# A change to a kernel

A Trainium2 kernel in raw Bass. Each change is traced through the code before it is run; then its result is given, and at the end why.

## The inputs

From the reference program:

~~~python
D_MODEL = 1024
BATCH = 1
SEQ = 1024
DEPTH = 1
DEC_BATCH = 8
DEC_SEQ = 4
PAST_LEN = 2048
PAGE_SIZE = 128
H_A = 8
DH_A = 64
W_A = H_A * DH_A
Q_BLOCK = 128
H_B = 8
DH_B = 64
W_B = H_B * DH_B
DECAY_LORA = 64
AAA_LORA = 64
GATE_LORA = 128
GN_EPS = 64e-5
N_GROUPS = 4
EXPERTS_PER_GROUP = 8
N_EXPERTS = N_GROUPS * EXPERTS_PER_GROUP
TOP_K_IN_GROUP = 2
D_EXPERT = 256
ROUTE_BLOCK = 256
NORM_EPS = 1e-6
FOX_COLS = 3 * W_A + H_A
RW_COLS = 3 * W_B + DECAY_LORA + AAA_LORA + GATE_LORA
GATE_COLS = 2 * D_MODEL
IN_COLS = FOX_COLS + RW_COLS + GATE_COLS
FOX_SPLITS = (W_A, 2 * W_A, 3 * W_A)
RW_SPLITS = (W_B, 2 * W_B, 3 * W_B, 3 * W_B + DECAY_LORA, 3 * W_B + DECAY_LORA + AAA_LORA)
kernel_name = "fox_rwkv7_hier_moe_step"
~~~

The reference program's inputs, by name, type and shape:

~~~text
x_prompt: float32 [1, 1024, 1024]
x_sample: float32 [8, 4, 1024]
cache_k: float32 [1, 160, 128, 8, 64]
cache_v: float32 [1, 160, 128, 8, 64]
cache_logf: float32 [1, 160, 128, 8]
page_table: int32 [8, 16]
state_wkv: float32 [1, 8, 8, 64, 64]
state_shift: float32 [1, 8, 1792]
norm_mix: float32 [1, 1024]
w_in: float32 [1, 1024, 5384]
b_f: float32 [1, 8]
mu_rw: float32 [1, 1792]
w0: float32 [1, 512]
w2: float32 [1, 64, 512]
a0: float32 [1, 512]
a2: float32 [1, 64, 512]
g2: float32 [1, 128, 512]
k_k: float32 [1, 512]
k_a: float32 [1, 512]
r_k: float32 [1, 8, 64]
lnx_w: float32 [1, 512]
lnx_b: float32 [1, 512]
p_a: float32 [1, 512, 1024]
p_b: float32 [1, 512, 1024]
w_o: float32 [1, 1024, 1024]
norm_ffn: float32 [1, 1024]
w_grp: float32 [1, 1024, 4]
w_exp: float32 [1, 1024, 32]
we_gate: float32 [1, 32, 1024, 256]
we_up: float32 [1, 32, 1024, 256]
we_down: float32 [1, 32, 256, 1024]
norm_final: float32 [1024]
~~~

## The kernel

This version passes the check below. Parts that the changes do not touch are left out, as marked.

~~~python
from contextlib import ExitStack, contextmanager
from itertools import accumulate
import numpy as np
import concourse.bass as bass
from concourse import mybir
P = 128
D = 1024
KD = D // P
SEQ, NB, TS = 1024, 8, 4
NS = NB * TS
NT = SEQ + NS
TT = SEQ // P
NTT = TT + 1
H, DH, W = 8, 64, 512
HP = H // 2
PAST, PAGE = 2048, 128
NPG = PAST // PAGE
NE, GR, EPG, DE = 32, 4, 8, 256
R = 96
EARLY = 2
# ... lines 21 to 25 left out
GATE_N, GATE_RING = NT // 3, 3
SUB = 32
# ... lines 28 to 50 left out
X = mybir.AxisListType.X
# ... lines 52 to 54 left out
VEC_AT, _n = {}, 0
# ... lines 56 to 59 left out
def shape_constants():
# ... lines 61 to 71 left out
    row, key = np.arange(P), np.arange(NS)
# ... lines 73 to 90 left out
CONST_AT, _n = {}, 0
# ... lines 92 to 99 left out
        self.sem, self.n = sem, 0
    def done(self, ins):
        ins.then_inc(self.sem, 1)
        self.n = self.n + 1
# ... lines 104 to 108 left out
def build(nc, a, upto=99):
    with ExitStack() as ctx:
        e = Shared()
        e.nc, e.a, e.ctx = nc, a, ctx
        e.sems, spare = {}, []
        def sem(name):
            if name not in e.sems:
                e.sems[name] = spare.pop() if spare else nc.alloc_semaphore(name=name)
            return e.sems[name]
        e.sem = sem
        e.sb = lambda name, shape, dt=F32: ctx.enter_context(nc.sbuf_tensor(name, shape, dt))
# ... lines 120 to 127 left out
        e.ones = e.sb("ones", [P, SEQ])
# ... lines 129 to 145 left out
        e.order_d = dram("sorted_tokens", (NT, 4), I32)
# ... lines 147 to 151 left out
        for n, stage in enumerate(STAGES):
            if n <= upto:
                stage(e)
            if n + 1 < len(STAGES):
                done = list(e.sems.values())
                e.sems.clear()
                spare.extend(nc.alloc_semaphore(name=f"stage{n + 1}_{x}") for x in range(SEMAPHORES[n + 1]))
                nc.clear_and_free_semaphores(done)
@contextmanager
def memory(e):
    with ExitStack() as ctx:
        sb = lambda name, shape, dt=F32: ctx.enter_context(e.nc.sbuf_tensor(name, shape, dt))
        ps = lambda name, shape, dt=F32: ctx.enter_context(e.nc.psum_tensor(name, shape, dt))
# ... lines 165 to 182 left out
def stage_fox(e):
    nc, a, sem = e.nc, e.a, e.sem
    N3 = NT // 3
    st = e.steps["dve"]
# ... lines 187 to 215 left out
    with memory(e) as (sb, ps), nc.Block() as block:
# ... lines 217 to 219 left out
        table, index = sb("table", [P, NB * NPG], I32), sb("page_index", [P, NB * NPG], I32)
# ... lines 221 to 229 left out
        spare = v_tok[:].rearrange("p t n -> p (t n)")
# ... lines 231 to 245 left out
        stat = work[:, 10820:10836].rearrange("p (u s x) -> p u s x", u=2, s=2)
# ... lines 247 to 254 left out
        early = [(e.oaT.rearrange("p h n -> p (h n)")[:, NT:NT + 6 * W].rearrange("p (i n) -> p i n", n=W), 6),
# ... lines 256 to 296 left out
        def _(sp):
# ... lines 298 to 327 left out
            for t in range(NTT):
# ... lines 329 to 334 left out
                if t == 5:
                    sp.wait_ge(c_stored, 16)
                    for s in range(2):
                        sp.dma_start(ckb[:, 0, s], e.c_rows[s:s + 1, :].to_broadcast([P, SEQ])).then_inc(ck_loaded[0], 16)
# ... lines 339 to 347 left out
            for s in range(2):
                sp.dma_start(ckb[:, 1, s], e.c_rows[2 + s:3 + s, :].to_broadcast([P, SEQ])).then_inc(ck_loaded[1], 16)
# ... lines 350 to 362 left out
        def _(pool):
# ... lines 364 to 375 left out
            pool.dma_start(table[:], a["page_table"].to_broadcast([P, NB * NPG])).then_inc(table_loaded, 16)
# ... lines 377 to 384 left out
            pool.tensor_scalar(index[:], table[:], float(PAGE), e.c("token")[:, 0:1], ALU.mult, ALU.add).then_inc(index_set, 1)
# ... lines 386 to 406 left out
        def _(pe):
# ... lines 408 to 602 left out
            def values(g, n):
# ... lines 604 to 621 left out
            def slot(x):
# ... lines 623 to 641 left out
        def _(act):
# ... lines 643 to 674 left out
            act.activation(ex, ex, ACT.Ln, bias=e.ones[0:H, 0:1]).then_inc(ln_ready, 1)
            for t in range(1, NTT):
                keep_values(t)
            def weigh(u, s):
                p, t = UNITS_A[u]
                n, at = (t + 1) * P, (2 * p + s) * TT + t
                act.wait_ge(biased, 2 * u + s + 1)
                act.activation(prob[:, u % 2, s, 0:n], prob[:, u % 2, s, 0:n], ACT.Exp, scale=-1.0,
                               bias=stat[:, u % 2, s, 0:1], accum_out=e.sums[:, at:at + 1]).then_inc(exped, 1)
# ... lines 684 to 713 left out
        def _(dve):
            dve.memset(e.ones[:], 1.0).then_inc(ones_set, 1)
# ... lines 716 to 738 left out
            dve.tensor_copy(spread[0:NS, TT], rstd[0:NS, TT:NTT].to_broadcast([NS, P])).then_inc(spread_set, 1)
# ... lines 740 to 798 left out
            def bias(u, s):
# ... lines 800 to 808 left out
                dve.tensor_tensor_reduce(prob[:, u % 2, s, 0:n], score[s][:, 0:n], ckb[:, p % 2, s, 0:n], -0.125, 3.0e38,
                                         ALU.add, ALU.min, stat[:, u % 2, s, 0:1]).then_inc(biased, 1)
# ... lines 811 to 834 left out
            def keys(g, n):
# ... lines 836 to 848 left out
                if n == CHUNKS - 1:
# ... lines 850 to 856 left out
                    dve.tensor_reduce(stat_d[:, 9:10], stat_d[:, 0:9], X, ALU.min).then_inc(d_biased, 1)
            def values(g, n):
# ... lines 859 to 865 left out
            def slot(x):
# ... lines 867 to 888 left out
def stage_rwkv_front(e):
    nc, a, sem = e.nc, e.a, e.sem
# ... lines 891 to 912 left out
    st = e.steps["dve"]
# ... lines 914 to 918 left out
    with memory(e) as (sb, ps), nc.Block() as block:
# ... lines 920 to 923 left out
        t0, t2, t3, t4 = (sb(f"rw_t{n}", [P, NT]) for n in (0, 2, 3, 4))
# ... lines 925 to 935 left out
        def _(sp):
# ... lines 937 to 949 left out
            for n in range(3, len(ORDER) + GATES // 2):
                sp.wait_ge(made, 2 * (n - 1))
                sp.dma_start(w[:, n % 2], a["w_in"][8 + ORDER[n] if n < len(ORDER) else 22 + n - len(ORDER)]).then_inc(w_loaded[n % 2], 16)
                if n < 3 + NTT:
                    sp.dma_start(e.y2_d.rearrange("(u p x) (h d) -> u p (x h) d", p=P, x=2, h=2)[n - 3],
                                 e.const[:, 0:512].unsqueeze(1).to_broadcast([P, 4, 512])).then_inc(y2_filled, 16)
# ... lines 956 to 963 left out
            def store_gate(h):
                j, at = h // 2, slice(h % 2 * HN, h % 2 * HN + HN)
                sp.wait_ge(gate_kept, h + 1)
                sp.dma_start(e.gate_d[j, :, at], (t3, t0)[j][:, at]).then_inc(gate_stored, 16)
# ... lines 968 to 1055 left out
        def _(act):
            for u in range(NU):
# ... lines 1058 to 1064 left out
                if u in at_z:
# ... lines 1066 to 1069 left out
                    act.activation(quarters(t0[:]), banks, ACT.Sigmoid, bias=e.v("w0")[:, p:p + 1]).then_inc(sg, 1)
# ... lines 1071 to 1087 left out
                if u - 2 in at_s:
                    p = at_s[u - 2]
                    t1 = t1s[p % 2]
# ... lines 1091 to 1109 left out
        def _(dve):
# ... lines 1111 to 1132 left out
            spare = e.alpha[:, HP - 1], e.beta[:, HP - 1]
# ... lines 1134 to 1137 left out
            for p in range(HP):
                r, k = e.rho[:, p], e.gamma[:, p]
                t1 = t1s[p % 2]
# ... lines 1141 to 1157 left out
                dve.tensor_tensor(t1[:, m], t3[:, m], t0[:, m], ALU.subtract).then_inc(cum_ready, 1)
# ... lines 1159 to 1189 left out
def stage_rwkv_scan(e):
    nc, a, sem = e.nc, e.a, e.sem
# ... lines 1192 to 1203 left out
    with memory(e) as (sb, ps), nc.Block() as block:
# ... lines 1205 to 1210 left out
        stat = sb("gn_stat", [P, 4, HP])
        gw = sb("gate_w", [P, 2, KD, P])
        ring = sb("t_ring", [P, RING_T, 2, HP, C])
        blocks, spare = sb("t_blocks_sb", [P, SUB, SUB]), sb("t_spare", [P, SUB // 2, SUB])
# ... lines 1215 to 1234 left out
        def _(sp):
# ... lines 1236 to 1239 left out
            for n, (kind, x) in enumerate(UNITS):
# ... lines 1241 to 1247 left out
                row, r = (j if kind == "gate" else 2 * KD + j), n % GATE_RING
                sp.dma_start(e.gate_d[row, :, third * GATE_N:(third + 1) * GATE_N], gate[:, r]).then_inc(gate_stored[r], 16)
# ... lines 1250 to 1255 left out
        def _(pool):
# ... lines 1257 to 1264 left out
            def store_blocks(g):
# ... lines 1266 to 1269 left out
                for y in range(2):
                    pool.wait_ge(turned, 2 * g + y + 1)
                    for x, b, at in quarters:
                        pool.dma_start(to(1, x, b)[:, y * SUB // 2:(y + 1) * SUB // 2], spare[at]).then_inc(turned_stored, 16)
# ... lines 1274 to 1435 left out
        def _(act):
# ... lines 1437 to 1445 left out
            for c in range(NCH + 1):
# ... lines 1447 to 1463 left out
                if B:
                    act.wait_ge(q["gn_var"], m + 1)
                    act.activation(stat[:, 2], stat[:, 1], ACT.Sqrt, scale=1.0 / DH, bias=e.eps[:, 1:2]).then_inc(q["gn_root"], 1)
# ... lines 1467 to 1473 left out
        def _(dve):
# ... lines 1475 to 1477 left out
            def solve(g):
# ... lines 1479 to 1490 left out
                for y in range(2):
# ... lines 1492 to 1494 left out
                    dve.tensor_copy(spare[:], half).then_inc(turned, 1)
                    yield
            def mask_grams(c, b):
# ... lines 1498 to 1500 left out
                dve.tensor_tensor(rt[:, b].rearrange("p y k h n -> p (y k h) n"),
                                  grams_p[:].rearrange("p y k h x n -> p (y k h) x n")[:, :, 0],
                                  e.c("upper_diag").unsqueeze(1).to_broadcast([P, 8, C]), ALU.mult).then_inc(q["kept_g"], 1)
# ... lines 1504 to 1514 left out
            def centre(c):
                dve.wait_ge(q["made_o"], c + 1)
                dve.reduce_sum(stat[:, 0].rearrange("p (y h) -> p y h", y=2), o_p, X).then_inc(q["gn_sum"], 1)
# ... lines 1518 to 1523 left out
                dve.reduce_sum(stat[:, 1], sqr[:], X).then_inc(q["gn_var"], 1)
            def normalise(c):
                dve.wait_ge(q["gn_root"], c + 1)
                dve.reciprocal(stat[:, 3], stat[:, 2]).then_inc(q["gn_rec"], 1)
# ... lines 1528 to 1555 left out
def stage_mix(e):
    nc, a, sem = e.nc, e.a, e.sem
    st = e.steps["dve"]
# ... lines 1559 to 1567 left out
    next_loaded, table_zero, gain_loaded, table_set = (sem("wo_loaded"), sem("table_zero"), sem("rs_gain_loaded"),
# ... lines 1569 to 1585 left out
    with memory(e) as (sb, ps), nc.Block() as block:
        wa, wb = sb("mix_wa", [P, WA, HP, P]), sb("mix_wb", [P, KD, HP, P])
        gate = sb("mix_gate", [P, 2, NT])
        gain = sb("rs_gain", [P, HP, NT])
        part = sb("mix_part", [P, 2, HN])
        parts = sb("mix_sample_parts", [P, 512])
        empty = sb("empty", [P, NE * e.CAP // P * 4], I32)
        spare = e.xnT.rearrange("p k n -> p (k n)")
# ... lines 1594 to 1614 left out
        def _(sp):
            for r in range(2 * KD):
# ... lines 1617 to 1622 left out
                if r == 1:
                    sp.dma_start(state, a["state"]).then_inc(state_loaded, 16)
                    sp.dma_start(gain[:], e.gate_d[2 * KD:].rearrange("h p n -> p h n")).then_inc(gain_loaded, 16)
# ... lines 1626 to 1759 left out
        def _(act):
            def keep_parts(v):
# ... lines 1762 to 1764 left out
                act.copy(parts[:], parts_p[:]).then_inc(parts_kept, 1)
# ... lines 1766 to 1776 left out
        def _(dve):
# ... lines 1778 to 1827 left out
            def finish():
                dve.wait_ge(root, 1)
                dve.wait_ge(gain_loaded, 16)
# ... lines 1831 to 1860 left out
            for n in range(2 * KD):
                branch_a(n)
                if n in (4, 5, 6, 7):
                    p = n - 4
                    dve.wait_ge(gain_loaded, 16)
# ... lines 1866 to 1899 left out
            st.then(dve, dve.tensor_tensor(ps_s, gs[:, KD:], sp_bank[:, 1], ALU.mult))
            st.then(dve, dve.tensor_tensor(mixed_s, mixed_s, ps_s, ALU.add))
# ... lines 1902 to 1907 stand in the diff
    (at, P) for at in range(FIN_ROWS * (GR - 1), NT, P))
N_EARLY = 2 * (GR - 1)
BUFFER_OF = (0, 1, 2, 3, 4, 5, 0, 1, 6)
N_BUFFERS = 7
def stage_experts(e):
    nc, a, sem = e.nc, e.a, e.sem
    st = e.steps["dve"]
    NW, NG, TILES = 4, NE // 4, NE * R // P
    NL = NW - EARLY
    BATCHES = ((0, 4), (4, 7), (7, NTT))
# ... lines 1918 to 1921 left out
    x1_stored, h_turned, hT_ready, logits_made, logits_kept = (sem("x1_stored"), sem("h_turned"), sem("hT_ready"),
                                                              sem("logits_made"), sem("logits_kept"))
# ... lines 1924 to 1938 stand in the diff
    more = {n: sem(f"more_{n}") for n in ("ent gathered loaded turned hT_act hT_dve made_gu silu acted a_turned aT_ready "
                                          "made_y y_ready scattered go").split()}
    with memory(e) as (sb, ps), nc.Block() as block:
        wgu_early, wd_early = sb("wgu", [P, EARLY, KD, 2 * DE]), sb("wd", [P, EARLY, 2, D])
        wgu_late = e.late[:, 0:NL * KD * 2 * DE].rearrange("p (u k n) -> p u k n", u=NL, k=KD)
        wd_late = e.late[:, NL * KD * 2 * DE:NL * 6 * D].rearrange("p (u k n) -> p u k n", u=NL, k=2)
        wgu = [wgu_early[:, u] for u in range(EARLY)] + [wgu_late[:, u] for u in range(NL)]
        wd = [wd_early[:, u] for u in range(EARLY)] + [wd_late[:, u] for u in range(NL)]
        x = e.late[:, NL * 6 * D:(NL * 6 + NW) * D].rearrange("p (u n) -> p u n", u=NW)
        ent = sb("moe_ent", [P, TILES, 4], I32)
        wo, wr = e.wo, e.wr
        spare = e.obT[:].rearrange("p h n -> p (h n)")
        rhT = spare[:, 2 * D:4 * D].rearrange("p (b k n) -> p b k n", b=2, k=KD)
        y = spare[:, 0:NW * D].rearrange("p (u n) -> p u n", u=NW)
        junk = e.beside_x1[:, 0:D]
        first = e.beside_x1[:, D:2 * D].rearrange("p (c n) -> p c n", c=2)
        hT = e.beside_x1[:, 0:2 * D].rearrange("p (d k n) -> p d k n", d=2, k=KD)
        act_g, act = (e.beside_x1[:, 2 * D + b * 2 * DE:2 * D + (b + 1) * 2 * DE].rearrange("p (d n) -> p d n", d=2)
                      for b in range(2))
        over_x1 = e.x1.rearrange("p t d -> p (t d)")
        pairs_of = lambda v, n: [v[:, b * 2 * D:(b + 1) * 2 * D].rearrange("p (j d) -> p j d", j=2) for b in range(n)]
        fy = (pairs_of(over_x1, 4) + pairs_of(wgu_early[:, 0].rearrange("p k n -> p (k n)"), 2)
              + pairs_of(x.rearrange("p u n -> p (u n)"), 1))
        gain = over_x1[:, 8 * D:9 * D]
        aT = sb("moe_aT", [P, 2, 2, P])
        more_ent = sb("moe_more_ent", [R, 4], I32)
        fent = sb("final_ent", [P, len(FINALS), 4], I32)
        fstat = sb("final_stat", [P, 3, len(FINALS)])
        stat = sb("h_stat", [P, 3, NTT])
# ... lines 1968 to 1971 left out
        prev = sb("r_prev", [P, NTT + 1, NE])
        s = sb("r_small", [P, 16, NTT])
# ... lines 1974 to 1979 stand in the diff
        hp = ps("h_p", [P, 2, 512])
        lp = ps("lg_p", [P, 512])
        rp = ps("rank_p", [P, 512])
        turned_p = hp[:].rearrange("p c (k n) -> p (c k) n", n=P)
        yp, gu, ap = xp[0], [xp[1][:, b] for b in range(2)], lp
        weight = lambda t: ent[:, t, 2:3].bitcast(F32)
        scale = lambda t: ent[:, t, 3:4].bitcast(F32)
# ... lines 1987 to 1990 left out
        def gather_rows(pool, out, token, done):
            pool.indirect_dma_start(out=out, out_offset=None, in_=e.x1_d, in_offset=bass.IndirectOffsetOnAxis(ap=token, axis=0),
                                    bounds_check=NTT * P - 1, oob_is_err=False).then_inc(done, 16)
        def scatter_rows(pool, src, row, done):
            pool.indirect_dma_start(out=e.y2_d, out_offset=bass.IndirectOffsetOnAxis(ap=row, axis=0), in_=src, in_offset=None,
                                    bounds_check=2 * NTT * P - 1, oob_is_err=False).then_inc(done, 16)
        def gather_results(pool, i, b, done):
            n = FINALS[i][1]
            pool.indirect_dma_start(out=fy[b][0:n].rearrange("p j d -> p (j d)"), out_offset=None,
                                    in_=e.y2_d.rearrange("(t j) d -> t (j d)", j=2),
                                    in_offset=bass.IndirectOffsetOnAxis(ap=fent[0:n, i, 0:1], axis=0),
                                    bounds_check=NTT * P - 1, oob_is_err=False).then_inc(done, 16)
        def scatter_results(pool, i, b, done):
            n = FINALS[i][1]
            pool.indirect_dma_start(out=a["y"], out_offset=bass.IndirectOffsetOnAxis(ap=fent[0:n, i, 0:1], axis=0),
# ... lines 2006 to 2030 left out
        def high_half(eng, d, n, done):
            gain_t = e.v("norm_ffn")[:, half:].unsqueeze(2).to_broadcast([P, half, n])
# ... lines 2033 to 2038 left out
        def more_rounds(eng, body, repeat, first=lambda: None):
            eng.wait_ge(count_set, 1)
# ... lines 2041 to 2048 left out
        @block.sync
        def _(sp):
# ... lines 2051 to 2056 stand in the diff
            for t in range(NTT):
                sp.wait_ge(added, t + 1)
                sp.dma_start(e.x1_d[t * P:(t + 1) * P, :], e.x1[:, t]).then_inc(x1_stored, 16)
            for u in range(NL):
                sp.dma_start(wgu_late[:, u], a["we_gu"][EARLY + u]).then_inc(gu_loaded[EARLY + u], 16)
            for u in range(NL):
                sp.dma_start(wd_late[:, u], a["we_down"][EARLY + u]).then_inc(wd_loaded[EARLY + u], 16)
            table = e.table_d.rearrange("(g x c) k -> c x g k", x=4, c=e.CAP)
# ... lines 2065 to 2073 stand in the diff
                sp.dma_start(wd[u], a["we_down"][ex]).then_inc(wd_loaded[u], 16)
            for g in range(1, NG):
# ... lines 2076 to 2080 left out
                    load_down(u, 4 * g + u)
                if g == 1:
# ... lines 2083 to 2092 stand in the diff
                sp.wait_ge(made_y, t + 3)
                for u in range(2, 4):
                    load_down(u, 4 * g + u)
            def body(m, ex, r):
                sp.wait_ge(more["gathered"], 16 * m + 16)
                sp.dma_start(wgu[0], a["we_gu"][ds(ex, 1)].squeeze(0)).then_inc(more["loaded"], 16)
                sp.dma_start(wd[0], a["we_down"][ds(ex, 1)].squeeze(0)).then_inc(more["loaded"], 16)
            more_rounds(sp, body, lambda i: None)
# ... lines 2101 to 2119 stand in the diff
            for t in range(NTT):
                pool.indirect_dma_start(out=e.order_d, out_offset=bass.IndirectOffsetOnAxis(ap=place_of[:, t:t + 1], axis=0),
                                        in_=rent[:, t, 0], in_offset=None, bounds_check=NT - 1, oob_is_err=False).then_inc(ordered, 16)
# ... lines 2123 to 2132 left out
                scatter_results(pool, i, BUFFER_OF[i], f_stored[BUFFER_OF[i]])
            for t in range(TILES):
# ... lines 2135 to 2142 stand in the diff
                        load(i)
                    pool.wait_ge(made_gu, TILES - 2)
                    for i in range(4, N_EARLY):
# ... lines 2146 to 2150 left out
                scatter_rows(pool, y[:, t % NW], ent[:, t, 1:2], scattered[t % NW])
                if t + NW < TILES:
                    gather_rows(pool, x[:, t % NW], ent[:, t + NW, 0:1], gathered[t % NW])
            results_in(TILES)
            load(N_EARLY)
            load(N_EARLY + 1)
            load(N_EARLY + 2)
# ... lines 2158 to 2162 left out
            def body(m, ex, r):
                pool.dma_start(more_ent[:], e.table_d[ds(ex * e.CAP + r * R, R), :]).then_inc(more["ent"], 16)
                pool.wait_ge(more["ent"], 16 * m + 16)
                pool.sem_inc(more["go"], 1)
                gather_rows(pool, x[0:R, 0], more_ent[:, 0:1], more["gathered"])
# ... lines 2168 to 2180 left out
        def _(pe):
# ... lines 2182 to 2217 left out
            def rank(i):
                t0, t1 = BATCHES[i]
                at = slice(t0 * NE, t1 * NE)
                pe.wait_ge(m_ready, i + 1)
                pe.matmul(rp[:, at], e.c("before"), both[:, t0:t1].rearrange("p t e -> p (t e)"), start=True, stop=False)
                mm = pe.matmul(rp[:, at], e.ones[:, 0:P], prev[:, t0:t1].rearrange("p t e -> p (t e)"), start=False, stop=True)
# ... lines 2224 to 2229 stand in the diff
            out(1, 1)
            turn_rows(0)
# ... lines 2232 to 2236 left out
            for t in range(2, NTT):
# ... lines 2238 to 2241 left out
                    out(t + 1, 1)
                logits(t)
# ... lines 2244 to 2250 stand in the diff
                after(pe, hT_dve, t)
                turn_tokens(pe, x[:, t % NW], P, turned)
            def products(t, ks):
                for k in ks:
                    if k == 0:
# ... lines 2256 to 2258 left out
                        for u in sorted({u for _, _, u in PIECES[t % 3]}):
                            after(pe, gu_loaded[u], 16 * (t // 3 + (u >= EARLY)))
# ... lines 2261 to 2267 left out
            def result(t):
                pe.wait_ge(aT_ready, t + 1)
                after(pe, y_ready, t)
                for u in sorted({u for _, _, u in PIECES[t % 3]}):
# ... lines 2272 to 2278 stand in the diff
                    turned_act(t - 1)
                products(t, (2, 3))
# ... lines 2281 to 2288 left out
            def body(m, ex, r):
                pe.wait_ge(more["gathered"], 16 * m + 16)
# ... lines 2291 to 2303 left out
        def _(act_e):
            def exps(i):
                t0, t1 = BATCHES[i]
                act_e.wait_ge(r_exp_in, i + 1)
                act_e.activation(gd[:, t0:t1], gd[:, t0:t1], ACT.Exp).then_inc(r_exped, 1)
                act_e.wait_ge(r_exp2_in, i + 1)
                act_e.activation(s[:, 8, t0:t1], s[:, 7, t0:t1], ACT.Exp).then_inc(r_exped2, 1)
            act_e.wait_ge(first_made, 2)
            act_e.copy(first[:, 1], hp[:, 1]).then_inc(first_kept[1], 1)
            for t in range(NTT):
                act_e.wait_ge(added, t + 1)
                act_e.activation(junk, e.x1[:, t], ACT.Square, accum_out=stat[:, 0, t:t + 1]).then_inc(sq, 1)
                act_e.wait_ge(sq, t + 1)
                act_e.activation(stat[:, 1, t:t + 1], stat[:, 0, t:t + 1], ACT.Sqrt, scale=1.0 / D,
                                 bias=e.eps[:, 0:1]).then_inc(std, 1)
                for i, (_, t1) in enumerate(BATCHES):
                    if t == t1:
                        exps(i)
            exps(len(BATCHES) - 1)
            act_e.activation(x.rearrange("p u (x n) -> p (u x) n", n=P), e.c("ident").unsqueeze(1).to_broadcast([P, NW * KD, P]),
                             ACT.Copy, scale=0.0).then_inc(x_zero, 1)
            def low(t):
                act_e.wait_ge(turned, t + 1)
                after(act_e, made_gu, t - 1)
                low_half(act_e, t % 2, P, hT_act)
            def deviation(i, b, sums, squares, roots, k):
                n = FINALS[i][1]
                act_e.wait_ge(sums, k + 1)
                act_e.activation(fy[b][0:n, 1], fy[b][0:n, 0], ACT.Square, accum_out=fstat[0:n, 0, i:i + 1]).then_inc(squares, 1)
                act_e.wait_ge(squares, k + 1)
                act_e.activation(fstat[0:n, 1, i:i + 1], fstat[0:n, 0, i:i + 1], ACT.Sqrt, scale=1.0 / D,
                                 bias=e.eps[0:n, 2:3]).then_inc(roots, 1)
            low(0)
            for t in range(TILES):
                if t + 1 < TILES:
# ... lines 2339 to 2344 stand in the diff
                    deviation(1, BUFFER_OF[1], f_sum, f_sq, f_std, 1)
            for i in range(2, len(FINALS)):
                deviation(i, BUFFER_OF[i], f_sum, f_sq, f_std, i)
            def body(m, ex, r):
                act_e.wait_ge(more["turned"], m + 1)
                low_half(act_e, 0, R, more["hT_act"])
                act_e.wait_ge(more["made_gu"], m + 1)
                act_e.activation(act_g[0:R, 0], gu[0][0:R, 0:DE], ACT.Silu, scale=more_scale).then_inc(more["silu"], 1)
            more_rounds(act_e, body, lambda i: deviation(i, 0, again["sum"], again["sq"], again["std"], i))
        @block.vector
        def _(dve):
            do = lambda ins: st.then(dve, ins)
            for j in range(2):
# ... lines 2358 to 2363 stand in the diff
                dve.wait_ge(x_loaded[t // 3], 16)
                dve.wait_ge(made, t + 1)
                dve.tensor_tensor(e.x1[0:n, t], e.x1[0:n, t], xp[t % 2][0:n].rearrange("p c n -> p (c n)"),
                                  ALU.add).then_inc(added, 1)
            def norm(t):
                dve.wait_ge(h_turned, t + 1)
                dve.tensor_tensor(rhT[:, t % 2], turned_p, e.v("norm_ffn").unsqueeze(2).to_broadcast([P, KD, P]),
                                  ALU.mult).then_inc(hT_ready, 1)
                dve.wait_ge(std, t + 1)
                dve.reciprocal(stat[:, 2, t:t + 1], stat[:, 1, t:t + 1]).then_inc(rstd, 1)
            def keep_logits(t):
                dve.wait_ge(rstd, t + 1)
                dve.wait_ge(logits_made, t + 1)
                dve.tensor_scalar(lg[:, t], lp[:, 0:GR + NE], stat[:, 2, t:t + 1], None, ALU.mult).then_inc(logits_kept, 1)
            def choose_group(i):
                t0, t1 = BATCHES[i]
                n, b = t1 - t0, slice(t0, t1)
                G, E = lg[:, b, 0:GR], lg[:, b, GR:]
                w4 = lambda v: v.unsqueeze(2).to_broadcast([P, n, GR])
                by_group = lambda v: v.rearrange("p t (g k) -> p (t g) k", g=GR)
                wide = lambda v: v.rearrange("p t g -> p (t g)").unsqueeze(2).to_broadcast([P, n * GR, EPG])
                dve.wait_ge(logits_kept, t1)
                do(dve.reduce_max(s[:, 0, b], G, X))
                dve.tensor_tensor(gd[:, b], G, w4(s[:, 0, b]), ALU.subtract).then_inc(r_exp_in, 1)
                do(dve.tensor_tensor(eq[:, b], G, w4(s[:, 0, b]), ALU.is_equal))
                do(dve.scalar_tensor_tensor(eq[:, b], eq[:, b], -99.0, e.c("expert_id")[:, 0:GR].unsqueeze(1).to_broadcast([P, n, GR]),
                                            ALU.mult, ALU.add))
                do(dve.tensor_reduce(s[:, 1, b], eq[:, b], X, ALU.min))
                do(dve.tensor_tensor(ohg[:, b], eq[:, b], w4(s[:, 1, b]), ALU.is_equal))
                st.done(dve.tensor_scalar(bias4[:, b], ohg[:, b], -NEG, NEG, ALU.mult, ALU.add))
                do(dve.tensor_copy(el[:, b], E))
                do(dve.tensor_tensor(by_group(el[:, b]), by_group(el[:, b]), wide(ohg[:, b]), ALU.mult))
                do(dve.tensor_tensor(by_group(el[:, b]), by_group(el[:, b]), wide(bias4[:, b]), ALU.add))
            def first_largest(i, at, onehot):
                t0, t1 = BATCHES[i]
                n, b = t1 - t0, slice(t0, t1)
                w32 = lambda v: v.unsqueeze(2).to_broadcast([P, n, NE])
                do(dve.reduce_max(s[:, at, b], el[:, b], X))
                do(dve.tensor_tensor(cand[:, b], el[:, b], w32(s[:, at, b]), ALU.is_equal))
                do(dve.scalar_tensor_tensor(cand[:, b], cand[:, b], -99.0, e.c("expert_id").unsqueeze(1).to_broadcast([P, n, NE]),
                                            ALU.mult, ALU.add))
                do(dve.tensor_reduce(s[:, at + 1, b], cand[:, b], X, ALU.min))
                do(dve.tensor_tensor(onehot[:, b], cand[:, b], w32(s[:, at + 1, b]), ALU.is_equal))
            def choose_experts(i):
                t0, t1 = BATCHES[i]
                b = slice(t0, t1)
# ... lines 2410 to 2413 left out
                if t0 == 0:
# ... lines 2415 to 2418 left out
                for t in range(t0, t1):
                    do(dve.tensor_tensor(prev[:, t + 1], prev[:, t], both[:, t], ALU.add))
                dve.sem_inc(m_ready, 1)
            def weigh(i):
                b = slice(*BATCHES[i])
                dve.wait_ge(r_exped, i + 1)
                do(dve.reduce_sum(s[:, 2, b], gd[:, b], X))
                do(dve.reciprocal(s[:, 2, b], s[:, 2, b]))
                dve.wait_ge(r_exped2, i + 1)
                do(dve.tensor_scalar(s[:, 9, b], s[:, 8, b], 1.0, None, ALU.add))
                do(dve.reciprocal(s[:, 9, b], s[:, 9, b]))
# ... lines 2430 to 2443 stand in the diff
                    do(dve.tensor_tensor(s[:, 11 + j, b], s[:, 11 + j, b], s[:, at, b], ALU.add))
# ... lines 2445 to 2453 stand in the diff
                do(dve.reduce_sum(in_group, total[:, 0:NE].rearrange("p (g k) -> p g k", g=GR), X))
                do(dve.tensor_scalar(in_group, in_group, 0.5, None, ALU.mult))
                do(dve.tensor_tensor_scan(upto, e.ones[:, 0:GR], in_group, 0.0, ALU.mult, ALU.add))
                st.done(dve.tensor_tensor(begin, upto, in_group, ALU.subtract))
                do(dve.tensor_tensor(total[:, NE:NE + GR - 1], e.c("early_rows"), upto[:, 0:GR - 1], ALU.subtract))
                do(dve.reduce_max(total[:, NE + GR - 1:], total[:, 0:NE + GR - 1], X))
                dve.tensor_copy(e.count[:], total[0:1, NE + GR - 1:]).then_inc(count_set, 1)
                do(dve.reduce_sum(gd[:].rearrange("p t g -> p (t g)"), rp[:, 0:NTT * NE].rearrange("p (q k) -> p q k", k=EPG), X))
                do(dve.scalar_tensor_tensor(gd[:], gd[:], 0.5, begin.unsqueeze(1).to_broadcast([P, NTT, GR]), ALU.mult, ALU.add))
                do(dve.tensor_tensor(gd[:], gd[:], ohg[:], ALU.mult))
                do(dve.reduce_sum(s[:, 15], gd[:], X))
                do(dve.scalar_tensor_tensor(s[:, 15, 0:1], s[:, 15, 0:1], e.c("is_sample"), e.c("beyond"), ALU.mult, ALU.add))
                dve.tensor_copy(place_of[:], s[:, 15]).then_inc(order_ready, 1)
            dve.wait_ge(first_made, 1)
            dve.tensor_copy(first[:, 0], hp[:, 0]).then_inc(first_kept[0], 1)
            add(0)
            for t in range(NTT):
# ... lines 2471 to 2476 stand in the diff
                if t + 1 < NTT:
                    add(t + 1)
                keep_logits(t)
# ... lines 2480 to 2492 stand in the diff
                after(dve, made_gu, t - 1)
# ... lines 2494 to 2506 left out
            def finish(i, b, roots, inverses, outs, k):
# ... lines 2508 to 2511 left out
                dve.scalar_tensor_tensor(fy[b][0:n, 1], fy[b][0:n, 0], fstat[0:n, 2, i:i + 1], gain[0:n], ALU.mult,
# ... lines 2513 to 2516 left out
            for t in range(TILES):
# ... lines 2518 to 2522 left out
                    finish_tile(1)
# ... lines 2524 to 2529 stand in the diff
                if t == TILES - 2:
# ... lines 2531 to 2538 left out
            for i in range(2, N_EARLY):
# ... lines 2540 to 2561 left out
SEMAPHORES = (100, 33, 44, 44, 102)
STAGES = [stage_fox, stage_rwkv_front, stage_rwkv_scan,
          stage_mix, stage_experts]
def layout(inputs):
    f = {n: np.asarray(v) for n, v in inputs.items()}
    a = {}
    prompt, sample = f["x_prompt"].reshape(SEQ, D), f["x_sample"].reshape(NS, D)
    a["x"] = np.concatenate([sample, np.zeros((P - NS, D), np.float32), prompt])
# ... lines 2570 to 2574 left out
    wf = np.zeros((KD, P, NS), np.float32)
    wf[:, :, :H] = w[:, 3 * W:FOX].reshape(KD, P, H)
    a["w_f"] = np.ascontiguousarray(wf.transpose(1, 0, 2))
    vec = np.zeros((P, NVEC), np.float32)
    for name, n in VEC_FIELDS:
        src = f[{"mu": "mu_rw"}.get(name, name)].reshape(-1)
        at = VEC_AT[name][0]
        if name == "b_f":
            vec[:H, at] = src
# ... lines 2584 to 2589 stand in the diff
    pages = f["cache_k"][0].reshape(-1, PAGE, HP, 2, DH)
    a["cache_kT"] = np.ascontiguousarray(pages.transpose(0, 3, 4, 2, 1).reshape(-1, P, HP * PAGE))
# ... lines 2592 to 2599 left out
    a["norm_final"] = f["norm_final"].reshape(1, D)
# ... lines 2601 to 2604 left out
    a["we_down"] = np.ascontiguousarray(f["we_down"][0].reshape(NE, 2, P, D).transpose(0, 2, 1, 3))
    return a
OUTS = {
    "y": [NTT * P, D], "k_out": [NT, W], "v_out": [NT, W], "logf_out": [NT, H],
# ... lines 2609 to 2637 left out
~~~

## The check

Each version is built for the chip and then run in the instruction-level simulator with its race detector on. The run must end, and the outputs must be finite and agree with the reference within bounds. A version can fail by a data race, a semaphore race, a deadlock, NaN or inf, wrong values, a read of memory that it has not written, or a refusal by the build. The simulator fills memory that was never written with NaN and refuses most reads of bytes that still belong to an earlier tile.

## Change 1, to the kernel above

~~~diff
--- before.py
+++ after.py
@@ -1902,6 +1902,11 @@
 ENTRIES = ((0, 0, R, 0, 0), (0, 96, 32, 1, 0), (1, 0, 64, 1, 32), (1, 64, 64, 2, 0), (2, 0, 32, 2, 64), (2, 32, R, 3, 0))
 PIECES = (((0, 32, 0), (32, 32, 0), (64, 32, 0), (96, 32, 1)), ((0, 64, 1), (64, 64, 2)),
           ((0, 32, 2), (32, 32, 3), (64, 32, 3), (96, 32, 3)))
+FIRST_ROWS = np.zeros((P, 2 * P), np.float32)
+for _t, _at, _n, _x, _row in ENTRIES:
+    if _t < 2:
+        FIRST_ROWS[:, _t * P + _at:_t * P + _at + _n] = _x * NT + _row + np.arange(_n)
+NOWHERE, MADE_AT = 4096, 288
 MORE = ((0, 32, 0), (32, 32, 0), (64, 32, 0))
 HALF_ROWS = FIN_ROWS // 2
 FINALS = tuple((HALF_ROWS * i, HALF_ROWS) for i in range(2 * (GR - 1))) + tuple(
@@ -1924,15 +1929,16 @@
     r_exp_in, r_exped, r_exp2_in, r_exped2, m_ready, ranked = (sem("r_exp_in"), sem("r_exped"), sem("r_exp2_in"),
                                                               sem("r_exped2"), sem("r_m_ready"), sem("r_ranked"))
     ent_ready, entered, w_early, x_zero = sem("ent_ready"), sem("entered"), sem("moe_w_early"), sem("moe_x_zero")
+    picked, ent_made, first_ent = sem("rows_picked"), sem("first_ent_made"), sem("first_ent")
     first_made, first_kept = sem("wo_first_made"), [sem(f"wo_first_kept{c}") for c in range(2)]
-    ent_loaded = [sem(f"ent_loaded{b}") for b in range(4)]
+    ent_third, ent_later = sem("ent_third_loaded"), sem("ent_later_loaded")
     gu_loaded, wd_loaded = ([sem(f"{n}_loaded{b}") for b in range(NW)] for n in ("gu", "wd"))
     gathered, scattered = ([sem(f"moe_{n}{b}") for b in range(NW)] for n in ("gathered", "scattered"))
     turned, hT_act, hT_dve = (sem(f"moe_{n}") for n in ("turned", "hT_act", "hT_dve"))
     made_gu, silu, acted, a_turned, aT_ready = (sem(f"moe_{n}") for n in ("made_gu", "silu", "acted", "a_turned", "aT_ready"))
     made_y, y_ready = sem("moe_made_y"), sem("moe_y_ready")
-    count_set, order_ready, ordered, fent_loaded, gain_loaded = (sem("count_set"), sem("order_ready"), sem("ordered"),
-                                                                 sem("fent_loaded"), sem("gain_loaded"))
+    count_set, order_ready, ordered, final_loaded = (sem("count_set"), sem("order_ready"), sem("ordered"),
+                                                     sem("final_loaded"))
     f_loaded, f_stored = ([sem(f"f_{n}{b}") for b in range(N_BUFFERS)] for n in ("loaded", "stored"))
     f_sum, f_sq, f_std, f_rstd, f_out = (sem(f"f_{n}") for n in ("sum", "sq", "std", "rstd", "out"))
     again = {n: sem(f"again_{n}") for n in "loaded sum sq std rstd out stored".split()}
@@ -1974,6 +1980,10 @@
         slot = sb("slot", [P, NTT, 2], I32)
         place_of = sb("sorted_place", [P, NTT], I32)
         rent = sb("ent", [P, NTT, 2, 4], I32)
+        first_rows = sb("first_rows", [P, 2 * P])
+        values, nowhere = sb("ent_values", [P, NTT, 2, 4]), sb("ent_nowhere", [P, 4])
+        first_sum = sb("first_ent_sum", [P, 2, 4])
+        hot = spare[:, 0:2 * D].rearrange("p (j t n) -> p j t n", j=2, t=4)
         total = sb("r_total", [P, NE + GR])
         groups = sb("r_groups", [P, 3, GR])
         xp = [ps(f"x1_p{b}", [P, 2, 512]) for b in range(2)]
@@ -2051,6 +2061,7 @@
             for b in range(3):
                 sp.dma_start(e.x1[:, 3 * b:3 * b + 3], a["x"][3 * b * P:(3 * b + 3) * P, :].rearrange("(t p) d -> p t d", p=P)
                              ).then_inc(x_loaded[b], 16)
+            sp.dma_start(first_rows[:], a["first_rows"]).then_inc(w_early, 16)
             for u in range(EARLY):
                 sp.dma_start(wgu_early[:, u], a["we_gu"][u]).then_inc(w_early, 16)
                 sp.dma_start(wd_early[:, u], a["we_down"][u]).then_inc(w_early, 16)
@@ -2065,9 +2076,10 @@
             by_group = ent[:].rearrange("p (g i) k -> p g i k", i=3)
             sp.wait_ge(entered, 16 * 2 * NTT)
             for i, at, n, x4, row in ENTRIES:
-                sp.dma_start(by_group[at:at + n, 0, i, :], table[row:row + n, x4, 0]).then_inc(ent_loaded[i], 16)
+                if i == 2:
+                    sp.dma_start(by_group[at:at + n, 0, i, :], table[row:row + n, x4, 0]).then_inc(ent_third, 16)
             for i, at, n, x4, row in ENTRIES:
-                sp.dma_start(by_group[at:at + n, 1:, i, :], table[row:row + n, x4, 1:]).then_inc(ent_loaded[3], 16)
+                sp.dma_start(by_group[at:at + n, 1:, i, :], table[row:row + n, x4, 1:]).then_inc(ent_later, 16)
             def load_gate_up(u, ex):
                 sp.dma_start(wgu[u], a["we_gu"][ex]).then_inc(gu_loaded[u], 16)
             def load_down(u, ex):
@@ -2083,10 +2095,10 @@
                     sp.wait_ge(ordered, 16 * NTT)
                     early = FIN_ROWS * (GR - 1)
                     sp.dma_start(fent[0:HALF_ROWS, 0:N_EARLY], e.order_d[0:early].rearrange("(i p) k -> p i k", p=HALF_ROWS)
-                                 ).then_inc(fent_loaded, 16)
-                    sp.dma_start(fent[:, N_EARLY:], e.order_d[early:].rearrange("(i p) k -> p i k", p=P)).then_inc(fent_loaded, 16)
+                                 ).then_inc(final_loaded, 16)
+                    sp.dma_start(fent[:, N_EARLY:], e.order_d[early:].rearrange("(i p) k -> p i k", p=P)).then_inc(final_loaded, 16)
                     sp.wait_ge(x1_stored, 16 * NTT)
-                    sp.dma_start(gain, a["norm_final"].to_broadcast([P, D])).then_inc(gain_loaded, 16)
+                    sp.dma_start(gain, a["norm_final"].to_broadcast([P, D])).then_inc(final_loaded, 16)
                 sp.wait_ge(made_gu, t + 3)
                 for u in range(2, 4):
                     load_gate_up(u, 4 * g + u)
@@ -2101,19 +2113,20 @@
         @block.gpsimd
         def _(pool):
             for i, (t0, t1) in enumerate(BATCHES):
+                if t1 == NTT:
+                    pool.wait_ge(x1_stored, 16 * NTT)
+                    pool.wait_ge(x_zero, 1)
+                    pool.wait_ge(first_ent, 1)
+                    for t in range(2):
+                        gather_rows(pool, x[:, t], ent[:, t, 0:1], gathered[t])
                 pool.wait_ge(ent_ready, i + 1)
                 for t in range(t0, t1):
                     for j in range(2):
                         pool.indirect_dma_start(out=e.table_d, out_offset=bass.IndirectOffsetOnAxis(ap=slot[:, t, j:j + 1], axis=0),
                                                 in_=rent[:, t, j], in_offset=None, bounds_check=NE * e.CAP - 1,
                                                 oob_is_err=False).then_inc(entered, 16)
-            pool.wait_ge(x1_stored, 16 * NTT)
-            pool.wait_ge(x_zero, 1)
-            for t in range(2):
-                pool.wait_ge(ent_loaded[t], 32)
-                gather_rows(pool, x[:, t], ent[:, t, 0:1], gathered[t])
-            pool.wait_ge(ent_loaded[2], 32)
-            pool.wait_ge(ent_loaded[3], 16 * 6)
+            pool.wait_ge(ent_third, 32)
+            pool.wait_ge(ent_later, 16 * len(ENTRIES))
             for t in range(2, NW):
                 gather_rows(pool, x[:, t], ent[:, t, 0:1], gathered[t])
             pool.wait_ge(order_ready, 1)
@@ -2135,8 +2148,7 @@
                 if t == TILES - 4:
                     pool.drain()
                 if t == TILES - 3:
-                    pool.wait_ge(fent_loaded, 32)
-                    pool.wait_ge(gain_loaded, 16)
+                    pool.wait_ge(final_loaded, 48)
                     results_in(TILES * (GR - 1) // GR)
                     pool.wait_ge(gu_loaded[NW - 1], 16 * NG)
                     for i in range(4):
@@ -2224,6 +2236,18 @@
                 if t1 == NTT:
                     mm = pe.matmul(rp[:, 480:480 + NE], e.ones[:, 0:P], prev[:, NTT], start=True, stop=True)
                 mm.then_inc(ranked, 1)
+            def first_entries(i):
+                t0, t1 = BATCHES[i]
+                pe.wait_ge(picked, 2 * i + 2)
+                for u in range(2):
+                    at = rp[:, MADE_AT + 4 * (2 * i + u):MADE_AT + 4 * (2 * i + u) + 4]
+                    if i == 0:
+                        pe.matmul(at, e.ones[:, 0:P], nowhere[:], start=True, stop=False)
+                    for t in range(t0, t1):
+                        for j in range(2):
+                            mm = pe.matmul(at, hot[:, j, t - t0, u * P:(u + 1) * P], values[:, t, j],
+                                           start=(i > 0 and t == t0 and j == 0), stop=(t == t1 - 1 and j == 1))
+                mm.then_inc(ent_made, 1)
             out_sample(0)
             out(1, 0)
             out_sample(1)
@@ -2244,7 +2268,10 @@
                 for i, (_, t1) in enumerate(BATCHES):
                     if t == t1:
                         rank(i)
+                    if t == min(t1 + 2, NTT - 1):
+                        first_entries(i)
             rank(len(BATCHES) - 1)
+            first_entries(len(BATCHES) - 1)
             def turn(t):
                 pe.wait_ge(gathered[t % NW], 16 * (t // NW + 1))
                 after(pe, hT_act, t)
@@ -2272,7 +2299,7 @@
                     after(pe, wd_loaded[u], 16 * (t // 3 + (u >= EARLY)))
                 down(pe, t % 2, PIECES[t % 3], made_y)
             turn(0)
-            pe.wait_ge(w_early, 32 * EARLY)
+            pe.wait_ge(w_early, 32 * EARLY + 16)
             for t in range(TILES):
                 products(t, (0, 1))
                 if t:
@@ -2339,6 +2366,8 @@
                     low(t + 1)
                 act_e.wait_ge(made_gu, t + 1)
                 after(act_e, acted, t - 1)
+                if t == 0:
+                    act_e.wait_ge(first_ent, 2)
                 act_e.activation(act_g[:, t % 2], gu[t % 2][:, 0:DE], ACT.Silu, scale=scale(t)).then_inc(silu, 1)
                 if t == TILES - 2:
                     deviation(0, BUFFER_OF[0], f_sum, f_sq, f_std, 0)
@@ -2358,6 +2387,10 @@
                 st.done(dve.tensor_copy(rent[:, :, j, 0], e.c("token")))
                 do(dve.tensor_scalar(s[:, 13 + j], e.c("token"), 2.0, float(j), ALU.mult, ALU.add))
                 st.done(dve.tensor_copy(rent[:, :, j, 1], s[:, 13 + j]))
+                st.done(dve.tensor_scalar(values[:, :, j, 0], e.c("token"), 1.0, -float(NOWHERE), ALU.mult, ALU.add))
+                st.done(dve.tensor_scalar(values[:, :, j, 1], s[:, 13 + j], 1.0, -float(NOWHERE), ALU.mult, ALU.add))
+            st.done(dve.memset(nowhere[:, 0:2], NOWHERE / P))
+            st.done(dve.memset(nowhere[:, 2:4], 0.0))
             do(dve.memset(prev[:, 0], 0.0))
             def add(t):
                 n = size(t)
@@ -2430,14 +2463,18 @@
                 do(dve.scalar_tensor_tensor(s[:, 9, b], s[:, 9, b], 2.0, s[:, 2, b], ALU.mult, ALU.mult))
                 do(dve.tensor_tensor(s[:, 10, b], s[:, 9, b], s[:, 8, b], ALU.mult))
                 for j, at in enumerate((4, 6)):
-                    st.done(dve.tensor_copy(rent[:, b, j, 2].bitcast(F32), s[:, 9 + j, b]))
-                    st.done(dve.tensor_copy(rent[:, b, j, 3].bitcast(F32), stat[:, 2, b]))
+                    st.done(dve.tensor_copy(values[:, b, j, 2], s[:, 9 + j, b]))
+                    st.done(dve.tensor_copy(values[:, b, j, 3], stat[:, 2, b]))
                     do(dve.tensor_scalar(s[:, at, b], s[:, at, b], 99.0, float(e.CAP), ALU.add, ALU.mult))
             def place(i):
                 t0, t1 = BATCHES[i]
                 b, first_tile = slice(t0, t1), slice(0, 1)
                 rank = rp[:, t0 * NE:t1 * NE].rearrange("p (t e) -> p t e", t=t1 - t0)
                 dve.wait_ge(ranked, i + 1)
+                if i == 0:
+                    dve.wait_ge(w_early, 32 * EARLY + 16)
+                else:
+                    dve.wait_ge(ent_made, i)
                 for j, (o, at) in enumerate(((o1, 4), (o2, 6))):
                     do(dve.tensor_tensor(tmp[:, b], o[:, b], rank, ALU.mult))
                     do(dve.reduce_sum(s[:, 11 + j, b], tmp[:, b], X))
@@ -2445,9 +2482,19 @@
                     if t0 == 0:
                         do(dve.scalar_tensor_tensor(s[:, 11 + j, first_tile], s[:, 11 + j, first_tile], e.c("is_sample"),
                                                     e.c("beyond"), ALU.mult, ALU.add))
-                    do(dve.tensor_copy(slot[:, b, j], s[:, 11 + j, b]))
+                    dve.tensor_tensor(hot[:, j, 0:t1 - t0], first_rows[:].unsqueeze(1).to_broadcast([P, t1 - t0, 2 * P]),
+                                      s[:, 11 + j, b].unsqueeze(2).to_broadcast([P, t1 - t0, 2 * P]),
+                                      ALU.is_equal).then_inc(picked, 1)
+                    st.done(dve.tensor_copy(slot[:, b, j], s[:, 11 + j, b]))
+                    st.done(dve.tensor_copy(rent[:, b, j, 2:4].bitcast(F32), values[:, b, j, 2:4]))
                 st.settle(dve)
                 dve.sem_inc(ent_ready, 1)
+            def keep_entries():
+                dve.wait_ge(ent_made, len(BATCHES))
+                parts = rp[:, MADE_AT:MADE_AT + 8 * len(BATCHES)].rearrange("p (i x) -> p x i", i=len(BATCHES))
+                do(dve.reduce_sum(first_sum[:].rearrange("p u k -> p (u k)"), parts, X))
+                dve.tensor_copy(ent[:, 0:2, 0:2], first_sum[:, :, 0:2]).then_inc(first_ent, 1)
+                dve.tensor_copy(ent[:, 0:2, 2:4].bitcast(F32), first_sum[:, :, 2:4]).then_inc(first_ent, 1)
             def sort_tokens():
                 in_group, upto, begin = (groups[:, n] for n in range(3))
                 do(dve.tensor_copy(total[:, 0:NE], rp[:, 480:480 + NE]))
@@ -2471,6 +2518,7 @@
                 norm(t)
                 for i, (_, t1) in enumerate(BATCHES):
                     if t == t1 + 1:
+                        weigh(i)
                         place(i)
                     if t == t1:
                         choose_experts(i)
@@ -2480,13 +2528,12 @@
                 for i, (_, t1) in enumerate(BATCHES):
                     if t == t1 - 1 < NTT - 1:
                         choose_group(i)
-                    if t == t1:
-                        weigh(i)
             end = len(BATCHES) - 1
             choose_group(end)
             choose_experts(end)
             weigh(end)
             place(end)
+            keep_entries()
             sort_tokens()
             def high(t):
                 dve.wait_ge(turned, t + 1)
@@ -2524,6 +2571,8 @@
                 if t + 1 < TILES:
                     high(t + 1)
                 dve.wait_ge(silu, t + 1)
+                if t == 0:
+                    dve.wait_ge(first_ent, 2)
                 after(dve, a_turned, t - 1)
                 dve.scalar_tensor_tensor(act[:, t % 2], gu[t % 2][:, DE:2 * DE], scale(t), act_g[:, t % 2], ALU.mult,
                                          ALU.mult).then_inc(acted, 1)
@@ -2584,6 +2633,7 @@
         else:
             vec[:, at:at + n] = src.reshape(n, P).T
     a["vec"] = vec
+    a["first_rows"] = FIRST_ROWS
     a["consts"] = np.ascontiguousarray(np.concatenate([CONSTS[n] for n in CONST_AT], 1))
     for name in ("cache_v", "w2", "a2", "g2", "w_o"):
         a[name] = f[name][0]
~~~

### Trace

1. The hunks, in order.
- Module level: adds `FIRST_ROWS` [128, 256], `NOWHERE` 4096 and `MADE_AT` 288.
- Semaphores: adds `picked`, `ent_made`, `first_ent`; `ent_loaded[4]` becomes `ent_third` and `ent_later`; `fent_loaded` and `gain_loaded` become `final_loaded`.
- Buffers: SBUF `first_rows`, `values`, `nowhere`, `first_sum`; the view `hot` over `spare[:, 0:2D]`.
- Sync: a load of `first_rows` on `w_early`; only entry `i == 2` of group 0 is still loaded from the table; three DMAs go to `final_loaded`.
- Gpsimd: the gathers of tiles 0 and 1 move before the last batch's entry scatters and wait on `first_ent`; other waits are renamed.
- PE: adds `first_entries(i)`, calls it inside the `t` loop and after it, and waits 80 on `w_early`.
- Act: a wait `first_ent >= 2` at t = 0.
- DVE: sets `values` and `nowhere`; `weigh` writes `values`; `place` writes `hot` and the last two fields of `rent`; `keep_entries` is new; `weigh(i)` moves next to `place(i)`; a wait at t = 0.
- Layout: `a["first_rows"]`.

2. Semaphore count. Three are added (`picked`, `ent_made`, `first_ent`). `ent_loaded` loses four and its two successors give back two; `fent_loaded` and `gain_loaded` become one. The net is 3 - 2 - 1 = 0, so the stage's 102 still holds.

3. `w_early`. The increments are 16 for `first_rows` and 2 × 2 × 16 = 64 for the weights, total 80. `32 * EARLY + 16` is 80. The Trainium skill (DMA page) says only the full count means that all data landed; both waiters use the full total. This closes.

`final_loaded` gets 3 × 16 = 48 and is waited at 48. `ent_third`: only `i == 2` of `ENTRIES` passes the `if`. Is the index `i` here the tuple's third-from-last field or the list position? The loop is `for i, at, n, x4, row in ENTRIES`, so `i` is the tile; two entries have 2, giving 32. `ent_later` gets 16 × 6 = 96. Both agree with the waits.

4. Do the first rows name the right slots? Tile 0: columns 0..95 hold 0..95, columns 96..127 hold 1056 + 0..31. Tile 1: 1056 + 32..95, then 2112 + 0..63. `place` compares with expert × `e.CAP` + rank. This agrees if `e.CAP` is 1056; the line that sets `e.CAP` is left out.

The arithmetic: `nowhere` contributes 128 × 32 = 4096 and a hit adds token - 4096, leaving the token. A miss leaves 4096, beyond the bounds 1151 and 2303, with weight 0.

5. Bank `rp`. Ranks use columns 0..287, the new sums 288..311, the totals 480..511: disjoint. Does a `start=True` of one group spoil another? The skill's PSUM page says that it clears bits over the bank, not data, so only groups open at once suffer. On PE `rank` and each `u` of `first_entries` issue their groups one after another, each finished before the next starts. For i = 0 the `nowhere` matmul starts and the rest accumulate; for i > 0 the first hit matmul starts. Closed.

Do PE writes meet DVE reads of the bank? `first_entries(i)` waits `picked >= 2i + 2`, and the j = 1 `hot` instruction comes after `do(...)` on the rank reads, so the reads are over. `place(i)` for i > 0 waits both `ranked` and `ent_made`. No collision there.

6. `hot` holds 2 × 4 × 256 = 2048 columns, equal to 2D, and the largest batch is 4 tiles. `place(1)` rewrites it after `ent_made >= 1`, so PE has finished reading. The view does not touch `rhT` at 2D..4D. `y` shares it, but `made_y` comes after all `first_entries` on PE. Whether the left-out `out` reads this part of `obT` is not printed. `values` is written with `st.done`, and a later `do` in `place` settles it before `picked` is raised.

7. Now the calls on PE. `TT` = 1024 / 128 = 8, so `NTT` = 9 and `BATCHES` is ((0, 4), (4, 7), (7, 9)). The loop is `for t in range(2, NTT)`, t = 2..8, and ends with `if t == t1: rank(i)` and `if t == min(t1 + 2, NTT - 1): first_entries(i)`.
- i = 0: t1 = 4, `rank(0)` at t = 4, `min(6, 8)` = 6, so `first_entries(0)` at t = 6.
- i = 1: t1 = 7, `rank(1)` at t = 7, `min(9, 8)` = 8, so `first_entries(1)` at t = 8.
- i = 2: t1 = 9, `rank(2)` never in the loop, `min(11, 8)` = 8, so `first_entries(2)` also at t = 8.

Is the last batch kept out of the loop by anything? The loop enumerates all of `BATCHES`, with no slice and no test on i. After the loop stand `rank(len(BATCHES) - 1)` and a second `first_entries(len(BATCHES) - 1)`. So the in-loop call for i = 2 precedes `rank(2)`.

8. What does that early call wait on? `pe.wait_ge(picked, 2 * i + 2)` is `picked >= 6`. The only increments are in `place`, two per call. `place(0)` runs at DVE t = 5 and `place(1)` at t = 8, leaving 4. The other two come from `place(2)`, after the DVE loop.

`place(2)` first does `dve.wait_ge(ranked, 3)`. `ranked` is raised once per `rank`; `rank(0)` and `rank(1)` give 2. The third is `rank(2)`, which stands behind the blocked wait in PE's own instruction stream. So PE waits for `picked` 6, DVE waits for `ranked` 3, and neither can move.

9. Could the run stop before this? The first batches pass: `place(0)` needs `ranked` 1, from PE t = 4; `first_entries(0)` at PE t = 6 needs `picked` 2, from DVE t = 5, which needs PE no later than t = 6 in the printed lines. `place(1)` at DVE t = 8 needs `ranked` 2 (PE t = 7) and `ent_made` 1 (PE t = 6). `first_entries(1)` at t = 8 needs `picked` 4, which follows. PE then arrives at the in-loop `first_entries(2)`.

10. Remaining places. Gpsimd waits `first_ent >= 1` before its last scatters; `first_ent` comes from `keep_entries`, which needs `ent_made` 3, not the scatters, so that order alone makes no cycle. It gathers on `first_ent` 1, after the integer fields are copied; the scale fields are waited at 2 by Act and DVE.

New SBUF is about 1.4 KiB per partition; the total cannot be formed from the printed lines. The new operands are fp32 in SBUF for PE, with PSUM read only by DVE, and are legal.

11. Weighing. The cycle of steps 7 and 8 rests wholly on printed lines and occurs on every schedule: PE blocks on `picked >= 6` at t = 8 while the only source of the last two increments blocks on `ranked >= 3`, which only PE's later `rank(2)` gives. The unprinted `e.CAP` and the operands of `out` stay minor doubts. The forecast is a deadlock.

Verdict before the run: it deadlocks (chance of passing: 2 in 100).

### Result

The version deadlocked.

~~~text
DeadlockException: Deadlock detected!
simulate(): machine quiescent with 48 timeline(s) still parked — deadlock:
  core 0 I-12025: parked on SemWait { wait: SyncWait { sync_type: semaphore, id: 202, ant_name: Some("stage4_81"), wait_mode: sem_ge_imm, wait_value: Some(288), wait_reg: None }, receive_overhead_ns: 0 }
  core 0 I-12234: parked on SemWait { wait: SyncWait { sync_type: semaphore, id: 197, ant_name: Some("stage4_76"), wait_mode: sem_ge_imm, wait_value: Some(1), wait_reg: None }, receive_overhead_ns: 8 }
  core 0 I-13044: parked on SemWait { wait: SyncWait { sync_type: semaphore, id: 199, ant_name: Some("stage4_78"), wait_mode: sem_ge_imm, wait_value: Some(6), wait_reg: None }, receive_overhead_ns: 29 }
[cut]
~~~

## Trying a fix

Steps 7 and 8 found it: the wait for 6 on `stage4_78` fits `picked >= 6` in the early `first_entries(2)`; 288 fits `entered`, 1 likely `first_ent`. The list is cut. The last batch must be kept out of the loop, leaving its call after `rank(2)`.

~~~diff
--- before.py
+++ after.py
@@ -2269,5 +2269,5 @@
                     if t == t1:
                         rank(i)
-                    if t == min(t1 + 2, NTT - 1):
+                    if t1 < NTT and t == min(t1 + 2, NTT - 1):
                         first_entries(i)
             rank(len(BATCHES) - 1)
~~~

The loop now calls `first_entries` for batches 0 and 1 only, so `rank(2)` raises `ranked` to 3, `place(2)` raises `picked` to 6, and the remaining call raises `ent_made` to 3, which `keep_entries` awaits. No count or space changes. What the deadlock could hide is a later fault: the unprinted `e.CAP` must be 1056, and `out` must not read the part of `obT` under `hot`. Both look likely to hold. Chance of passing: 87 in 100.

The patched version passed the check.

The pass confirms, in the simulator (the patched version was not run on a chip), that the call ahead of `rank(2)` caused the deadlock. The printed part of the message does not show DVE's wait on `ranked`; that half of the cycle rests on the printed code. The patch cures the fault and gives up nothing: that call could never finish, and the one after the loop remains. The other printed batch tests, such as `t == t1` and `t == t1 + 1`, need no mending.

## Why change 1 failed

An increment that needs a later instruction of the waiting queue cannot release the wait. The rule follows from the order of the waiting engine's stream: a wait holds back the increments that stand behind it. Before the change, PE's loop tested only `t == t1`, which 9 never meets, so the last batch was handled after the loop alone. The Trainium skill's debugging page names unsatisfiable semaphore waits as a cause of hangs, so a chip would hang too (not run).

The trace in hindsight. The forecast was right, and steps 7 and 8 decided it. Step 3 offers "the tuple's third-from-last field" as one reading of `i`; that is not where it stands, since `i` is the first of five fields, but the step's conclusion that `i` is the tile is right. Step 10's "about 1.4 KiB" is false: 1024 + 288 + 16 + 32 = 1,360 bytes, about 1.33 KiB. Step 4 rested on the left-out `e.CAP`, and step 6 left open the operands of `out`. The wait for 6 fits step 9, since the first two batches had passed. The patched version's pass settles, for the simulator, the doubts on `e.CAP`, space and `out`.

To carry over. For each wait, follow the increments that it needs back through the other engines: none of them may depend on an instruction that stands later in the waiting queue. A clamp such as `min(t1 + 2, NTT - 1)` can put a batch's wait ahead of the instruction that feeds it, so evaluate it for every batch, the last one included.
